# A change to a kernel

A Trainium2 kernel in Tile. Each change is traced through the code before it is run; then its result is given, and at the end why.

## The inputs

From the reference program:

~~~python
D_MODEL = 1024
BATCH = 1
SEQ = 1024
DEPTH = 1
MIX_WIDTH = D_MODEL
N_MIXERS = 4
GROUP_WIDTH = MIX_WIDTH // N_MIXERS
HEADS_PER_GROUP = 4
HEAD_DIM = GROUP_WIDTH // HEADS_PER_GROUP
SGU_CHUNK = 128
SC_WIDTH = 3
DN_CONV_WIDTH = 4
DN_CHUNK = 64
GLA_CHUNK = 64
GLA_GATE_RANK = 16
GLA_GATE_TEMP = 16.0
D_FF = ((8 * D_MODEL // 3 + 255) // 256) * 256
EPS = 1e-6
_G = GROUP_WIDTH
_H = HEADS_PER_GROUP
IN_SPLITS = (_G, _G,
             _G, _G, _G,
             _G, _G, _G, _H, _H, _G,
             _G, _G, _G, GLA_GATE_RANK, _G)
IN_COLS = sum(IN_SPLITS)
kernel_name = "hybrid_sgu_shortconv_gdn_gla"
_first_inputs = setup_inputs
_narrow_inputs = setup_inputs
~~~

The reference program's inputs, by name, type and shape:

~~~text
x: float32 [1, 1024, 1024]
norm1_w: float32 [1, 1024]
w_in: float32 [1, 1024, 3352]
sgu_ln_w: float32 [1, 256]
sgu_ln_b: float32 [1, 256]
sgu_w_spatial: float32 [1, 4, 128, 128]
sgu_b_spatial: float32 [1, 4, 128]
sc_conv_w: float32 [1, 3, 256]
dn_conv_w: float32 [1, 4, 768]
dn_a_log: float32 [1, 4]
dn_dt_bias: float32 [1, 4]
dn_norm_w: float32 [1, 64]
gla_w_gate2: float32 [1, 16, 256]
gla_gate_bias: float32 [1, 256]
gla_norm_w: float32 [1, 64]
w_out: float32 [1, 1024, 1024]
norm2_w: float32 [1, 1024]
w_gate_up: float32 [1, 1024, 5632]
w_down: float32 [1, 2816, 1024]
final_norm_w: float32 [1024]
~~~

## The kernel

This version passes the check below. Parts that the changes do not touch are left out, as marked.

~~~python
from contextlib import ExitStack
import concourse.bass as bass
import concourse.tile as tile
from concourse import mybir
from concourse._compat import with_exitstack
from concourse.masks import make_identity
F32 = mybir.dt.float32
F32R = mybir.dt.float32r
BF16 = mybir.dt.bfloat16
I32 = mybir.dt.int32
AF = mybir.ActivationFunctionType
ALU = mybir.AluOpType
AX = mybir.AxisListType
P = 128
T = 1024
HT = 512
KT = 8
NF = 22
EPS = 1e-6
NTM = 280
GG = (2.0, 1.5, 1.5)
GA = (3.0, 3.0)
GD = (4.0, 1.5, 1.5)
GN = (1.5, 2.5, 1.0)
GC = (4.0, 6.0, 6.0, 3.0)
GK = (1.0, 3.0, 2.0, 1.0)
GI = (6.0, 48.0)
GM = (4.0, 2.0, 2.0, 1.0, 1.0)
GS = (1.28, 1.28)
GP = (2.0,)
GO = (1.28, 2.5, 1.28)
@with_exitstack
def trunk_kernel(ctx: ExitStack, tc: tile.TileContext, A: dict, dump=None):
    nc = tc.nc
    mm = nc.tensor.matmul
    act = nc.scalar.activation
    V = nc.vector
    G = nc.gpsimd
    MUL, ADD, SUB, MAX, MIN = ALU.mult, ALU.add, ALU.subtract, ALU.max, ALU.min
    cp = ctx.enter_context(tc.tile_pool(name="cp", bufs=1))
    sb = ctx.enter_context(tc.tile_pool(name="sb", bufs=1))
    ps = ctx.enter_context(tc.tile_pool(name="ps", bufs=4, space=bass.MemoryType.PSUM))
    dr = ctx.enter_context(tc.tile_pool(name="dr", bufs=1, space=bass.MemoryType.DRAM))
    uid = [0]
    def nm(s):
        uid[0] += 1
        return f"{s}_{uid[0]}"
    def psg():
        return ps.tile([P, HT], F32, tag="g", name=nm("psg"), bufs=4)
    def psm():
        return ps.tile([P, HT], F32, tag="m", name=nm("psm"), bufs=4)
    def tl(shape, tag, bufs=1, dt=F32):
        return sb.tile(shape, dt, tag=tag, name=nm(tag), bufs=bufs)
    def dmp(name, ap):
        if dump is not None and name in dump:
            nc.gpsimd.dma_start(out=dump[name], in_=ap)
    def S(i, shape, dt=F32):
        return sb.tile(shape, dt, tag=f"S{i}", name=nm(f"S{i}"), bufs=1)
    cA = cp.tile([P, 126], F32, name="cA")
    nc.scalar.dma_start(out=cA, in_=A["cA"])
    w1c, w2c, wfc = cA[:, 0:8], cA[:, 8:16], cA[:, 16:24]
    scw = cA[:, 24:30]
    dnw = cA[:, 30:54]
    glb = cA[:, 54:56]
    dnn, gln = cA[:, 56:57], cA[:, 57:58]
    alog, dtb = cA[:, 58:90], cA[:, 90:122]
    lnw, lnb = cA[:, 122:124], cA[:, 124:126]
    cB = cp.tile([P, 768], F32, name="cB")
    bsp = cB[:, 0:256]
    wsT = cB[:, 256:768]
    g2 = cp.tile([16, 256], F32, name="g2")
    ident = cp.tile([P, P], F32, name="ident")
    make_identity(nc, ident)
    ones = cp.tile([P, P], F32, name="ones")
    G.memset(ones, 1.0)
    bones = cp.tile([P, P], F32, name="bones")
    G.memset(bones, 1.0)
    G.affine_select(out=bones[:, 0:64], in_=bones[:, 0:64], pattern=[[0, 64]], compare_op=ALU.is_ge,
                    fill=0.0, base=63, channel_multiplier=-1)
    G.affine_select(out=bones[:, 64:128], in_=bones[:, 64:128], pattern=[[0, 64]], compare_op=ALU.is_ge,
                    fill=0.0, base=-64, channel_multiplier=1)
    upper = cp.tile([P, P], F32, name="upper")
    G.affine_select(out=upper, in_=bones, pattern=[[1, P]], compare_op=ALU.is_ge,
                    fill=0.0, base=0, channel_multiplier=-1)
    u64 = cp.tile([P, 64], F32, name="u64")
    V.tensor_tensor(u64, upper[:, 0:64], upper[:, 64:128], ADD)
    slow = cp.tile([P, 64], F32, name="slow")
    V.tensor_scalar(slow, u64, 1.0, None, SUB)
    imask = cp.tile([P, 64], I32, name="imask")
    V.tensor_copy(imask, u64)
    m64 = cp.tile([P, 256], BF16, name="m64")
    G.memset(m64, 1.0)
    G.memset(m64[:, 0:256:64], 0.0)
    hsel = cp.tile([P, 4], F32, name="hsel")
    V.tensor_scalar(hsel[:, 0:2], bones[:, 0:65:64], 1.0 / 64, None, MUL)
    V.tensor_scalar(hsel[:, 2:4], bones[:, 0:65:64], 64.0 * EPS, None, MUL)
    one1 = ones[:, 0:1]
    def rsqrt(out, ssum, scale, eps, n):
        v = tl([P, n], "rv", 1)
        V.tensor_scalar(v, ssum, scale, eps, MUL, ADD)
        t = tl([P, n], "rt", 1)
        act(t, v, AF.Sqrt)
        r = tl([P, n], "rr", 1)
        V.reciprocal(r, t)
        V.tensor_tensor(t, r, r, MUL)
        V.tensor_tensor(t, t, v, MUL)
        V.tensor_scalar(t, t, -0.5, 1.5, MUL, ADD)
        V.tensor_tensor(out, r, t, MUL)
    def tok_sums(p, src, n):
        for i in range(n):
            mm(p[:, i:i + 1], lhsT=src[:, i * P:(i + 1) * P], rhs=one1, start=True, stop=True)
    def spread(p, r, n):
        for i in range(n):
            dg = tl([P, P], "Sst", 2)
            V.tensor_scalar(dg, ident, r[:, i:i + 1], None, MUL)
            mm(p[:, i * P:(i + 1) * P], lhsT=ones, rhs=dg, start=True, stop=True)
    def wtile(src, nk, ncol):
        n = nk * ncol
        raw = tl([P, n], "wr", 3)
        nc.sync.dma_start(out=raw, in_=src)
        hi = tl([P, n], "wh", 4, F32R)
        act(hi, raw, AF.Copy)
        lo = tl([P, n], "wl", 4, F32R)
        V.tensor_tensor(lo, raw, hi.bitcast(F32), SUB)
        return lambda k: (hi[:, k * ncol:(k + 1) * ncol], lo[:, k * ncol:(k + 1) * ncol])
    def wcol(src):
        a = wtile(src[:, 0:512], 4, P)
        b = wtile(src[:, 512:1024], 4, P)
        return lambda k: a(k) if k < 4 else b(k - 4)
    def mm3(out, w, hi, lo, start, stop):
        mm(out, lhsT=w[0], rhs=hi, start=start, stop=False)
        mm(out, lhsT=w[0], rhs=lo, start=False, stop=False)
        mm(out, lhsT=w[1], rhs=hi, start=False, stop=stop)
    def hs(h):
        return slice(h * HT, (h + 1) * HT)
    def big():
        return tl([P, KT, HT], "big", 4, F32R)
    xh, xl = [], []
    for _ in range(2):
        xh.append(big())
        xl.append(big())
    acc = tl([P, T], "yA")
    def tmw(k):
        return wtile(A["w_tm1"][:, k * NTM:(k + 1) * NTM], 1, NTM)
    pt0 = [psm(), psm(), psm(), psg()]
    pu0 = [psg(), psg()]
    def mm_tm(p, xhk, xlk, w, k):
        hi, lo = w
        mm(p[:, 0:NTM], lhsT=xhk, rhs=hi, start=k == 0, stop=False)
        mm(p[:, 0:NTM], lhsT=xhk, rhs=lo, start=False, stop=False)
        mm(p[:, 0:NTM], lhsT=xlk, rhs=hi, start=False, stop=k == KT - 1)
    wu0 = None
    for k in range(KT):
        xk = tl([P, T], "t4", 3)
        for h in range(2):
            nc.sync.dma_start(out=xk[:, hs(h)], in_=A["x"][k * P:(k + 1) * P, hs(h)])
        wt = tmw(k)
        if k % 4 == 0:
            wu0 = wtile(A["w_in"][0][:, k * P:(k + 4) * P], 4, P)
        for h in range(2):
            act(xh[h][:, k, :], xk[:, hs(h)], AF.Copy, scale=w1c[:, k:k + 1])
            V.scalar_tensor_tensor(xl[h][:, k, :], xk[:, hs(h)], w1c[:, k:k + 1],
                                   xh[h][:, k, :].bitcast(F32), MUL, SUB)
        if k == 0:
            act(acc, xk, AF.Square)
        else:
            sq = tl([P, T], "praw", 2)
            act(sq, xk, AF.Square)
            G.tensor_tensor(acc, acc, sq, ADD)
        for ii in range(4):
            o = ii * P
# ... lines 172 to 177 left out
    G.affine_select(out=wsT3, in_=wsT3, pattern=[[0, 4], [1, P]], compare_op=ALU.is_ge,
                    fill=0.0, base=0, channel_multiplier=-1)
    rstdb = cp.tile([P, T], F32, name="rstdb")
    rstdc = cp.tile([P, 8], F32, name="rstdc")
# ... lines 182 to 188 left out
    pend, queue, done = [], [], set()
    class Col:
        def __init__(self, name, load, steps):
            self.name, self.load, self.steps = name, load, steps
            self.w = self.it = None
        def prep(self):
            if self.w is None:
                self.w = self.load()
    def flush():
        while pend:
            pend.pop(0)()
    def step():
        c = queue[0]
        c.prep()
        if c.it is None:
            c.it = c.steps(c.w)
        if next(c.it, None) is None:
            queue.pop(0)
            pend.append(lambda: done.add(c.name))
            return False
        return True
    def fill(us):
        n = max(1, round(us / 0.64))
        old = pend[:]
        del pend[:]
        for i in range(n):
            while queue and not step():
                pass
            if i == min(n - 1, 3):
                for f in old:
                    f()
                old = []
        for f in old:
            f()
    def need(name):
        while name not in done:
            if queue and any(c.name == name for c in queue):
                step()
                if len(pend) > 3:
                    pend.pop(0)()
            else:
                flush()
                assert name in done, name
        flush()
    def col_in(name, j, evac, post=None):
        def steps(w):
            for h in range(2):
                p = psg()
                for k in range(KT):
                    mm3(p, w(k), xh[h][:, k, :], xl[h][:, k, :], k == 0, k == KT - 1)
                    if h == 0 and k == 5 and len(queue) > 1:
                        queue[1].prep()
                    if k < KT - 1:
                        yield 1
                pend.append(lambda h=h, p=p: evac(h, p))
                yield 1
            if post is not None:
                pend.append(post)
        queue.append(Col(name, lambda: wcol(A["w_in"][j]), steps))
    def ev_scale(get, off=0):
        def f(h, p):
            dst = get() if callable(get) else get
            V.tensor_tensor(dst[:, off + h * HT:off + (h + 1) * HT], p, rstdb[:, hs(h)], MUL)
        return f
    def lazy(make):
        box = []
        def get():
            if not box:
                box.append(make())
            return box[0]
        return get
    half = [slice(0, 64), slice(64, 128)]
    def bc64(t):
        return t.unsqueeze(2).broadcast_to([P, 32, 64])
    def bcu(t, n=32):
        return t.unsqueeze(1).broadcast_to([P, n, 64])
    def v3(t):
        return t.rearrange("p (n t) -> p n t", t=64)
    def tny(n=32):
        return tl([P, n], "tn32", 14)
    def by_pos(dst, src, n, gap=0.0):
        for g in range(n // 4):
            p = psm()
            for q in range(4):
                nc.tensor.transpose(p[0:64, q * P:(q + 1) * P], src(4 * g + q), ident)
            pv = p[0:64].rearrange("p (n r d) -> p r n d", r=2, d=64)
            for hr in range(2):
                act(dst[half[hr], 4 * g:4 * g + 4, :], pv[:, hr], AF.Copy)
            if gap:
                fill(gap)
# ... lines 279 to 282 left out
    def ev_tm1(i, p):
        rs1 = rstdc[:, i:i + 1]
        act(abg[:, i, :], p[:, 256:280], AF.Copy, scale=rs1)
        act(va[:, i, :], p[:, 0:256], AF.Gelu_apprx_tanh, scale=rs1)
        st = tl([P, 6], "st6", 2)
        V.bn_stats(st, va[:, i, :])
        V.bn_aggr(mv[:, i, :], st)
# ... lines 290 to 349 left out
    dab = dr.tile([8, T], F32, name="dab")
# ... lines 351 to 374 left out
    qs = tl([P, 8, 4], "qs")
    def c_input(kind, hp):
        def make():
            t = tl([P, T + 3], "praw", 2)
            G.memset(t[:, 0:3], 0.0)
            return t
# ... lines 381 to 472 left out
    hs4 = cB[0:4, 0:256]
    def onorm(o, h, nw, qsum, gap):
        sq = tl([P, 2, HT], "t4", 3)
        act(sq, o[:, :, hs(h)], AF.Square)
        fill(gap[0])
        p = psm()
        for i in range(4):
            for hp in range(2):
                c = 4 * i + 2 * hp
                mm(p[:, c:c + 2], lhsT=sq[:, hp, i * P:(i + 1) * P], rhs=hsel[:, 0:2], start=True, stop=True)
        rr = tl([P, 16], "rn", 2)
        if qsum is None:
            rsqrt(rr, p[:, 0:16], 1.0, EPS, 16)
        else:
            v = tl([P, 16], "rn", 2)
            V.tensor_tensor(v, p[:, 0:16], qsum[:, 4 * h:4 * h + 4, :].rearrange("p i r -> p (i r)"), ADD)
            rsqrt(rr, v, 1.0, 0.0, 16)
        fill(gap[1])
        pT = psm()
        for i in range(4):
            nc.tensor.transpose(pT[0:4, i * P:(i + 1) * P], rr[:, 4 * i:4 * i + 4], ident)
        row = tl([4, HT], "t4", 3)
        act(row, pT[0:4, :], AF.Copy)
        fill(gap[2])
        for hp in range(2):
            rb = psm()
            mm(rb, lhsT=hs4[:, hp * P:(hp + 1) * P], rhs=row, start=True, stop=True)
            V.scalar_tensor_tensor(o[:, hp, hs(h)], o[:, hp, hs(h)], nw, rb, MUL, MUL)
    def zcol(name, j, z, post=None):
        def p2():
            act(z(), z(), AF.Silu)
            if post is not None:
                post()
        col_in(name, j, ev_scale(z), p2)
# ... lines 507 to 510 left out
    G.affine_select(out=h4v, in_=h4v, pattern=[[-2, 2], [-1, 2], [0, 64]], compare_op=ALU.is_equal,
                    fill=0.0, base=0, channel_multiplier=1)
# ... lines 513 to 528 left out
    act(ue, ue, AF.Exp, scale=-1.0)
# ... lines 530 to 563 left out
    dgr = dr.tile([32, P], F32, name="dgr")
    nc.scalar.dma_start(out=dgr, in_=grow)
    Em = S(4, [P, 32, 64])
    EG = S(5, [P, 32, 64])
# ... lines 568 to 579 left out
    def b_mix(hp):
        tb = lazy(lambda: tl([P, T], "t4", 3))
        col_in(f"b_c{hp}", 14 + 3 * hp, ev_scale(tb))
        def make():
            t = tl([P, T + 3], "praw", 2)
            G.memset(t[:, 0:2], 0.0)
            return t
# ... lines 587 to 590 left out
        def ev_ch(h, p):
            t, ch = tb(), cb()
            V.tensor_tensor(t[:, hs(h)], t[:, hs(h)], rstdb[:, hs(h)], MUL)
            V.tensor_tensor(ch[:, 2 + h * HT:2 + (h + 1) * HT], p, t[:, hs(h)], MUL)
        def post():
            ch = cb()
            act(y, ch[:, 0:T], AF.Copy, scale=w[:, 0:1])
            for i in (1, 2):
                V.scalar_tensor_tensor(y, ch[:, i:i + T], w[:, i:i + 1], y, MUL, ADD)
            V.tensor_tensor(y, y, rstdb, MUL)
        col_in(f"b_h{hp}", 15 + 3 * hp, ev_ch, post)
        def ev_y(h, p):
            V.tensor_tensor(y[:, hs(h)], y[:, hs(h)], p, MUL)
        col_in(f"b_b{hp}", 16 + 3 * hp, ev_y, lambda: dmp(f"y{2 + hp}", y))
    yB = tl([P, 2, T], "yB")
    b_mix(0)
    for h in range(2):
        onorm(oD, h, gln, None, GN)
    def zD(hp):
        z = lazy(lambda: tl([P, T], "t4", 3))
        def post():
            V.tensor_tensor(yt[6 + hp], yt[6 + hp], z(), MUL)
            dmp(f"y{6 + hp}", yt[6 + hp])
        zcol(f"d_z{hp}", 20 + hp, z, post)
    for hp in range(2):
        zD(hp)
    b_mix(1)
    zc = [lazy(lambda: tl([P, T], "praw", 2)) for _ in range(2)]
    def load_z():
        w = [wcol(A["w_in"][22 + hp]) for hp in range(2)]
        return lambda hp, k: w[hp](k)
    def steps_z(w):
        for h in range(2):
            for hp in range(2):
                p = psg()
                for k in range(KT):
                    mm3(p, w(hp, k), xh[h][:, k, :], xl[h][:, k, :], k == 0, k == KT - 1)
                    if k < KT - 1:
                        yield 1
                def evac(h=h, hp=hp, p=p):
                    z = zc[hp]()
                    V.tensor_tensor(z[:, hs(h)], p, rstdb[:, hs(h)], MUL)
                    act(z[:, hs(h)], z[:, hs(h)], AF.Silu)
                pend.append(evac)
                if hp == 0:
                    yield 1
            if h == 0:
                yield 1
    queue.append(Col("c_z", load_z, steps_z))
    need("c01")
    need("c11")
    dmp("kq0", kq[0])
    ktok = S(7, [P, 32, 64])
    by_pos(ktok, lambda u: kq[u // 16][:, u % 16, 0, :], 32, GK[0])
    ks = tny()
    for g in range(2):
        sq = tl([P, 16, 64], "t4", 3)
        act(sq, ktok[:, 16 * g:16 * g + 16, :], AF.Square)
        V.tensor_reduce(ks[:, 16 * g:16 * g + 16], sq, axis=AX.X, op=ADD)
    rk = tny()
    rsqrt(rk, ks, 1.0, EPS, 32)
    br = tny()
    V.tensor_tensor(br, beta, rk, MUL)
# ... lines 654 to 656 left out
    L = S(6, [P, 32, 64])
# ... lines 658 to 676 left out
    dL = dr.tile([2, 2, 32, 32, 32], F32, name="dL")
# ... lines 678 to 688 left out
    dmp("attnT", attnT)
    need("c20")
    need("c21")
    vtok = S(2, [P, 32, 64])
    vc = vch()
    by_pos(vtok, lambda u: vc[:, u // 16, (u % 16) * 64:(u % 16 + 1) * 64], 32, GK[3])
    LT = S(1, [P, 2, 32, 32])
    Lb, TT = LT[:, 0], LT[:, 1]
    XT = S(3, [P, 2, 1024])
# ... lines 698 to 707 left out
    TN = XT[:, 1].rearrange("p (a b) -> p a b", b=32)
    V.tensor_copy(TN, TT.rearrange("p c j -> p j c"))
    dT = dr.tile([2, 2, 32, 32, 32], F32, name="dT")
    dA = dr.tile([2, 2, 32, 32, 32], F32, name="dA")
# ... lines 712 to 714 left out
    AY = S(3, [P, 2, 32, 32])
    Ai, Yb = AY[:, 0], AY[:, 1]
    for r in range(2):
# ... lines 718 to 722 left out
        G.memset(Ti[r * 64 + 32:r * 64 + 64, :, 0:32], 0.0)
    need("c_z")
    mh, ml = [], []
    order = [0, 1, 2, 3, 6, 7]
    for h in range(2):
        mh.append(big())
        ml.append(big())
        for kt in order:
            act(mh[h][:, kt, :], yt[kt][:, hs(h)], AF.Copy)
            V.tensor_tensor(ml[h][:, kt, :], yt[kt][:, hs(h)], mh[h][:, kt, :].bitcast(F32), SUB)
    x2 = []
    def x_tile(t):
        g = len(x2) // 2
        G.dma_start(out=t, in_=A["x"][g * 256:(g + 1) * 256, :].rearrange("(a p) t -> p a t", p=P))
        x2.extend([t[:, 0, :], t[:, 1, :]])
    x_tile(tl([P, 2, T], "yA"))
    x_tile(tl([P, 2, T], "yB"))
    x_tile(S(8, [P, 2, T]))
    def col_out(ct):
        def load():
            a = wtile(A["w_out"][ct][:, 0:512], 4, P)
            b = wtile(A["w_out"][ct][:, 512:768], 2, P)
            return lambda q: a(q) if q < 4 else b(q - 4)
        def steps(w):
            for h in range(2):
                p = psg()
                for q, kt in enumerate(order):
                    mm3(p, w(q), mh[h][:, kt, :], ml[h][:, kt, :], q == 0, q == 5)
                    if h == 0 and q == 4 and len(queue) > 1:
                        queue[1].prep()
                    if q < 5:
                        yield 1
                def evac(h=h, p=p):
                    xs = x2[ct][:, hs(h)]
                    V.tensor_tensor(xs, p, xs, ADD)
                pend.append(evac)
                yield 1
        queue.append(Col(f"o{ct}", load, steps))
    for ct in range(8):
        col_out(ct)
    fill(GM[0])
    for g in range(2):
        p = psm()
        for q in range(16):
            u = 16 * g + q
            for r in range(2):
                lo, hi = r * 64, r * 64 + 32
                mm(p[lo:hi, q * 32:q * 32 + 32], lhsT=L[hi:hi + 32, u, 0:32], rhs=Ti[hi:hi + 32, u, 32:64],
                   start=True, stop=True, tile_position=(hi, lo))
        for r in range(2):
            act(Yb[r * 64:r * 64 + 32, 16 * g:16 * g + 16, :].rearrange("p u c -> p (u c)"),
                p[r * 64:r * 64 + 32, :], AF.Copy)
    fill(GM[1])
    for g in range(2):
        p = psm()
        for q in range(16):
            u = 16 * g + q
            for r in range(2):
                lo, hi = r * 64, r * 64 + 32
                mm(p[lo:hi, q * 32:q * 32 + 32], lhsT=Ai[lo:hi, u, :], rhs=Yb[lo:hi, u, :],
                   start=True, stop=True, tile_position=(lo, lo))
        for r in range(2):
            act(Ti[r * 64:r * 64 + 32, 16 * g:16 * g + 16, 32:64],
                p[r * 64:r * 64 + 32, :].rearrange("p (u c) -> p u c", c=32), AF.Copy)
    dmp("Ti", Ti)
    TV = S(3, [P, 32, 64])
# ... lines 789 to 791 left out
    def units(dst, lh, rh):
        for g in range(4):
            p = psm()
            for q in range(8):
                for r in half:
                    mm(p[r, q * 64:(q + 1) * 64], lhsT=lh[r, 8 * g + q, :], rhs=rh[r, 8 * g + q, :],
                       start=True, stop=True)
            act(dst[:, 8 * g:8 * g + 8, :].rearrange("p u c -> p (u c)"), p, AF.Copy)
    units(us, TV, vtok)
    V.tensor_tensor(Ti, Ti, bc64(nbeg), MUL)
    wT = S(3, [P, 32, 64])
    fill(GM[3])
    units(wT, ktok, Ti)
    V.tensor_tensor(ktok, ktok, bc64(kds), MUL)
    x_tile(S(1, [P, 2, T]))
    dmp("wT", wT)
    dmp("us", us)
    fill(GM[4])
    def split_c(h):
        for hp in range(2):
            y = oC[:, hp, hs(h)]
            V.tensor_tensor(y, y, zc[hp]()[:, hs(h)], MUL)
            act(mh[h][:, 4 + hp, :], y, AF.Copy)
            V.tensor_tensor(ml[h][:, 4 + hp, :], y, mh[h][:, 4 + hp, :].bitcast(F32), SUB)
    oC = S(2, [P, 2, T])
    usv = us.rearrange("p (a n) c -> p a n c", a=2)
    Sst = None
    for n in range(16):
        if n % 4 == 0:
            po = psm()
            pov = po.rearrange("p (a q c) -> p a q c", a=2, q=4)
        if n == 0:
            vn = usv[:, :, 0, :]
        else:
            vn = tl([P, 2, 64], "vn", 2)
            pv = psm()
            for hp in range(2):
                for r in half:
                    mm(pv[r, hp * 64:(hp + 1) * 64], lhsT=wT[r, hp * 16 + n, :], rhs=Sst[r, hp, :],
                       start=True, stop=True)
            V.tensor_tensor(vn, pv[:, 0:P].rearrange("p (a e) -> p a e", a=2), usv[:, :, n, :], ADD)
            fill(GS[0])
        if n < 15:
            Sn = tl([P, 2, 64], "Sst", 2)
# ... lines 836 to 840 left out
            for hp in range(2):
                if n == 0:
                    V.tensor_copy(Sn[:, hp, :], p2[:, hp * 64:(hp + 1) * 64])
                else:
                    V.scalar_tensor_tensor(Sn[:, hp, :], Sst[:, hp, :], decC[:, hp * 16 + n:hp * 16 + n + 1],
                                           p2[:, hp * 64:(hp + 1) * 64], MUL, ADD)
        for hp in range(2):
            for r in half:
                o = pov[r, hp, n % 4, :]
                if n > 0:
                    mm(o, lhsT=Sst[r, hp, :], rhs=qg[r, hp * 16 + n, :], start=True, stop=False)
                mm(o, lhsT=vn[r, hp, :], rhs=attnT[r, hp * 16 + n, :], start=n == 0, stop=True)
        fill(GS[1])
        if n % 4 == 3:
            act(oC[:, :, (n // 4) * 256:(n // 4 + 1) * 256], po.rearrange("p (a t) -> p a t", a=2), AF.Copy)
        if n < 15:
            Sst = Sn
        if n == 8:
            onorm(oC, 0, dnn, qs, GO)
            split_c(0)
    dmp("oC", oC)
    acc2 = cB[:, 256:768]
    xd = dr.tile([T, T], F32, name="xd")
    def col_out2(h, j):
        def steps(w):
            for c in range(2):
                ct = j + 4 * c
                p = psg()
                for i in range(2):
                    mm3(p, w(2 * c + i), mh[h][:, 4 + i, :], ml[h][:, 4 + i, :], i == 0, i == 1)
                    if i == 0:
                        yield 1
                if c == 1 and len(queue) > 1:
                    queue[1].prep()
                def evac(ct=ct, p=p):
                    xs = x2[ct][:, hs(h)]
                    V.tensor_tensor(xs, p, xs, ADD)
                    if ct == 0:
                        act(acc2, xs, AF.Square)
                    else:
                        sq = tl([P, HT], "t4", 3)
                        act(sq, xs, AF.Square)
                        G.tensor_tensor(acc2, acc2, sq, ADD)
                    nc.scalar.dma_start(out=xd[ct * P:(ct + 1) * P, hs(h)], in_=xs)
                pend.append(evac)
                if c == 0:
                    yield 1
        queue.append(Col(f"p{h}{j}", lambda: wtile(A["w_out2"][j], 4, P), steps))
    def stats(h):
        p = psm()
        tok_sums(p, acc2, 4)
        r4 = tl([P, 4], "r4", 2)
        rsqrt(r4, p[:, 0:4], 1.0 / T, EPS, 4)
        rr = psm()
        spread(rr, r4, 4)
        act(rstdb[:, hs(h)], rr, AF.Copy)
    for j in range(4):
        col_out2(0, j)
    onorm(oC, 1, dnn, qs, GO)
    split_c(1)
    need("p03")
    for j in range(4):
        col_out2(1, j)
    fill(GP[0])
    stats(0)
    hh, hl = big(), big()
    B = {}
    def split_h0(k):
        xs = x2[k][:, hs(0)]
        act(hh[:, k, :], xs, AF.Copy, scale=w2c[:, k:k + 1])
        V.scalar_tensor_tensor(hl[:, k, :], xs, w2c[:, k:k + 1], hh[:, k, :].bitcast(F32), MUL, SUB)
    for k in range(KT):
        fill(1.28)
        split_h0(k)
    need("p13")
    B["1"] = hh[:, 0:4, :], hl[:, 0:4, :]
    B["2"] = hh[:, 4:8, :], hl[:, 4:8, :]
    def mmp(p, w, b):
        for k in range(4):
            c = slice(k * P, (k + 1) * P)
            mm3(p, (w[0][:, c], w[1][:, c]), B[b][0][:, k, :], B[b][1][:, k, :], k == 0, k == 3)
    ring = [0, None, 4]
    def entry():
        i = ring[0] % ring[2]
        ring[0] += 1
        if i < 4:
            return tl([P, HT], "wh", 4, F32R), tl([P, HT], "wl", 4, F32R)
        if i % 2 == 0:
            ring[1] = tl([P, 2, 2, HT], ("yA", "yB")[(i - 4) // 2], 1, F32R)
        return ring[1][:, i % 2, 0, :], ring[1][:, i % 2, 1, :]
    def split_w(raw):
        hi, lo = entry()
        act(hi, raw, AF.Copy)
        V.tensor_tensor(lo, raw, hi.bitcast(F32), SUB)
        return hi, lo
    NPRE = 2
    p1s, nb, sv = {}, [0], {}
    def bank():
        nb[0] += 1
        return psg() if nb[0] % 2 else psm()
    def copy_p1(f, p):
        p1s[f] = tl([P, HT], "t2", 2)
        act(p1s[f], p, AF.Copy)
    def pair(tag, n):
        return tl([P, T + 3] if tag == "praw" else [P, T], tag, n)[:, 0:T].rearrange("p (a c) -> p a c", a=2)
    def add_c11(f, p):
        sv[f] = [pair("t4", 3)]
        s0 = sv[f][0][:, 0]
        V.tensor_tensor(s0, p, p1s[f], ADD)
        G.tensor_tensor(s0, s0, rstdb[:, hs(0)], MUL)
        act(s0, s0, AF.Silu)
    pre = []
    for f in range(NPRE):
        raw = tl([P, HT], "wr", 3)
        nc.sync.dma_start(out=raw, in_=A["w_gu"][2 * f][:, 0:HT])
        a11 = split_w(raw)
        raw = tl([P, HT], "wr", 3)
        nc.sync.dma_start(out=raw, in_=A["w_gu"][2 * f][:, HT:T])
        pre.append((a11, split_w(raw)))
    for f in range(NPRE):
        p = bank()
        mmp(p, pre[f][0], "1")
        copy_p1(f, p)
    def tparts(n, tags):
        if n in B:
            return B[n]
        if len(tags) == 1:
            t = big()
            B[n] = t[:, 0:4, :], t[:, 4:8, :]
        else:
            B[n] = S(tags[0], [P, 4, HT], F32R), S(tags[1], [P, 4, HT], F32R)
        return B[n]
    def put(n, tags, j, raw, scale=None):
        hi, lo = tparts(n, tags)
        if scale is None:
            act(hi[:, j, :], raw, AF.Copy)
            V.tensor_tensor(lo[:, j, :], raw, hi[:, j, :].bitcast(F32), SUB)
        else:
            act(hi[:, j, :], raw, AF.Copy, scale=scale)
            V.scalar_tensor_tensor(lo[:, j, :], raw, scale, hi[:, j, :].bitcast(F32), MUL, SUB)
    for j in range(4):
        wa, wb = w2c[:, j:j + 1], w2c[:, j + 4:j + 5]
        b12, t = tl([P, HT], "t4", 3), tl([P, HT], "t4", 3)
        act(b12, x2[j][:, hs(1)], AF.Copy, scale=wa)
        V.scalar_tensor_tensor(b12, x2[j][:, hs(0)], wa, b12, MUL, SUB)
        V.scalar_tensor_tensor(t, x2[j + 4][:, hs(1)], wb, b12, MUL, ADD)
        put("T2", (5, 6), j, t)
        put("T1", (3, 4), j, b12, -1.0)
        V.scalar_tensor_tensor(t, x2[j + 4][:, hs(0)], wb, t, MUL, SUB)
        put("T4", (7, 2), j, t)
    for f in range(NPRE):
        p = bank()
        mmp(p, pre[f][1], "2")
        pre[f] = p
    stats(1)
    raws = {}
    def load_raw(f):
        if f < NPRE:
            tag = ("praw", "t4")[f]
            shape = ([P, T + 3], [P, T])[f]
            g, u = [tl(shape, tag, 2 + f)[:, 0:T].rearrange("p (a c) -> p a c", a=2) for _ in range(2)]
        else:
            t = S((1, 8)[f % 2], [P, 2, 2, HT])
            g, u = t[:, 0], t[:, 1]
        nc.sync.dma_start(out=g, in_=A["w_gu"][2 * f].rearrange("p (a c) -> p a c", a=2))
        nc.sync.dma_start(out=u, in_=A["w_gu"][2 * f + 1].rearrange("p (a c) -> p a c", a=2))
        s1 = tl([P, HT], "wr", 3)
        raws[f] = {"A11": g[:, 0], "A12": g[:, 1], "A21": u[:, 0], "A22": u[:, 1], "S1": s1}
    def sums(f):
        r = raws[f]
        G.tensor_tensor(r["S1"], r["A21"], r["A22"], ADD)
        r["S2"] = r["A11"]
        r["S3"] = r["A21"]
        G.tensor_tensor(r["S3"], r["A11"], r["A21"], SUB)
        return r
    def sums2(f):
        r = raws[f]
        G.tensor_tensor(r["S2"], r["S1"], r["A11"], SUB)
    def sums3(f):
        r = raws[f]
        r["S4"] = r["A12"]
        G.tensor_tensor(r["S4"], r["A12"], r["S2"], SUB)
    full = [("A11", "1"), ("S2", "T2"), ("S1", "T1"), ("A22", "T4"), ("S3", "T3"), ("A12", "2"), ("S4", "22")]
    seq = []
    for f in range(NF):
        seq += [(f,) + q for q in full if f >= NPRE or q[0] not in ("A11", "A12")]
    ws = {}
    def prep(i):
        if i >= len(seq):
            return
        f, a = seq[i][:2]
        if f not in raws:
            load_raw(f)
        r = raws[f]
        first = a == ("A11" if f >= NPRE else "S2")
        if first:
            if f >= NPRE:
                ws[i] = split_w(r["A11"])
            sums(f)
            sums2(f)
            if f < NPRE:
                sums3(f)
                ws[i] = split_w(r["S2"])
            if f + 1 < NF and f >= NPRE - 1:
                load_raw(f + 1)
            return
        ws[i] = split_w(r[a])
        if a == "A12":
            sums3(f)
    actd = dr.tile([NF * P, T], F32, name="actd")
    later = []
    def finish(f, s, v):
        for h in range(2):
            V.tensor_tensor(v[:, h, :], v[:, h, :], s[:, h, :], MUL)
        nc.scalar.dma_start(out=actd[f * P:(f + 1) * P, :].rearrange("p (a c) -> p a c", a=2), in_=v)
    u23, pk = {}, {}
    def combine(f, a, p):
        if a == "A11":
            copy_p1(f, p)
        elif a == "S2":
            if f < NPRE:
                add_c11(f, pre[f])
            u23[f] = pair("praw", 2)
            V.tensor_tensor(u23[f][:, 0], p, p1s[f], ADD)
        elif a in ("S1", "A22"):
            pk[a] = p
        elif a == "S3":
            u2, u3 = u23[f][:, 0], u23[f][:, 1]
            v = pair("t4", 3)
            V.tensor_tensor(u3, p, u2, ADD)
            V.tensor_tensor(v[:, 1], pk["S1"], u3, ADD)
            V.tensor_tensor(v[:, 0], pk["A22"], u3, ADD)
            V.tensor_tensor(u2, pk["S1"], u2, ADD)
            for h in (1, 0):
                G.tensor_tensor(v[:, h], v[:, h], rstdb[:, hs(h)], MUL)
            sv[f, 1] = v
        elif a == "A12":
            add_c11(f, p)
        elif a == "S4":
            s, v = sv[f][0], sv[f, 1]
            V.tensor_tensor(s[:, 1], p, u23[f][:, 0], ADD)
            G.tensor_tensor(s[:, 1], s[:, 1], rstdb[:, hs(1)], MUL)
            act(s[:, 1], s[:, 1], AF.Silu)
            later.append((f, s, v))
    load_raw(0)
    LOOK = 3
    for i in range(LOOK):
        prep(i)
    for j in range(4):
        wa, wb = w2c[:, j:j + 1], w2c[:, j + 4:j + 5]
        t = tl([P, HT], "t4", 3)
        act(t, x2[j][:, hs(1)], AF.Copy, scale=wa)
        V.scalar_tensor_tensor(t, x2[j + 4][:, hs(1)], wb, t, MUL, SUB)
        put("T3", (0,), j, t)
        put("22", (0,), j, x2[j + 4][:, hs(1)], wb)
    done_i = LOOK
    for i, (f, a, b) in enumerate(seq):
        if f == NPRE and a == "A11":
            ring[2] = 8
            ring[0] = 0
        p = bank()
        mmp(p, ws.pop(i), b)
        look = LOOK if f < NPRE else 6
        while done_i <= i + look:
            prep(done_i)
            done_i += 1
        combine(f, a, p)
        if later and (a == "S1" or f == NF - 1 and a == "S4"):
            finish(*later.pop(0))
    for x in later:
        finish(*x)
    wds = {}
    slots = [5, 6, 3, 4, 7, 2, "c", "c", "a", "a", "b", "b"]
    bigt = {}
    def wd_tile(f):
        if f < 12:
            t = slots[f]
            if isinstance(t, int):
                return S(t, [P, 2, T], F32R)
            if t not in bigt:
                bigt[t] = tl([P, 2, 2, T], "big", 4, F32R)
                return bigt[t][:, 0]
            return bigt[t][:, 1]
        return tl([P, 2, T], ("yA", "yB", "S1", "S8")[f % 4], 1, F32R)
    def load_wd(f):
        t = wd_tile(f)
        raw = tl([P, T], "t4", 3)
        nc.sync.dma_start(out=raw, in_=A["w_down"][f * P:(f + 1) * P, :])
        act(t[:, 0, :], raw, AF.Copy)
        V.tensor_tensor(t[:, 1, :], raw, t[:, 0, :].bitcast(F32), SUB)
        wds[f] = t
    def load_act(f, h):
        raw = tl([P, HT], "wr", 3)
        nc.sync.dma_start(out=raw, in_=actd[f * P:(f + 1) * P, hs(h)])
        hi, lo = tl([P, HT], "wh", 4, F32R), tl([P, HT], "wl", 4, F32R)
        act(hi, raw, AF.Copy)
        V.tensor_tensor(lo, raw, hi.bitcast(F32), SUB)
        return hi, lo
    def down(p, ct, f, a, t, start, stop):
        c = slice(ct * P, (ct + 1) * P)
        mm3(p[:, t], (wds[f][:, 0, c], wds[f][:, 1, c]), a[0][:, t], a[1][:, t], start, stop)
    def resid(p, ct, t, xo, acc, eng):
        n = t.stop - t.start
        xs = xo[:, ct, t]
        V.tensor_tensor(xs, p[:, t], xs, ADD)
        if ct == 0:
            act(acc[:, 0:n], xs, AF.Square)
        else:
            sq = tl([P, HT], "praw", 2)
            act(sq[:, 0:n], xs, AF.Square)
            eng.tensor_tensor(acc[:, 0:n], acc[:, 0:n], sq[:, 0:n], ADD)
    def final(h, t, xo, acc, pa, pb):
        n = (t.stop - t.start) // P
        tok_sums(pa, acc, n)
        r4 = tl([P, 4], "r4", 2)
        rsqrt(r4[:, 0:n], pa[:, 0:n], 1.0 / T, EPS, n)
        spread(pb, r4, n)
        o = h * HT
        for ct in range(8):
            xs = xo[:, ct, t]
            V.scalar_tensor_tensor(xs, pb[:, 0:n * P], wfc[:, ct:ct + 1], xs, MUL, MUL)
            if ct % 4 == 3:
                nc.sync.dma_start(out=A["out"][(ct - 3) * P:(ct + 1) * P, o + t.start:o + t.stop].rearrange("(a p) t -> p a t", p=P),
                                  in_=xo[:, ct - 3:ct + 1, t])
    allt = slice(0, HT)
    order1 = [18, 19, 20, 21] + list(range(18))
    def residual(h):
        xo = tl([P, KT, HT], "big", 4)
        G.dma_start(out=xo, in_=xd[:, hs(h)].rearrange("(a p) t -> p a t", p=P))
        return xo
    load_wd(0)
    nxt = load_act(0, 0)
    pd = [psg() for _ in range(4)] + [psm() for _ in range(4)]
    xo = None
    for f in range(NF):
        a = nxt
        if f + 1 < NF:
            load_wd(f + 1)
            nxt = load_act(f + 1, 0)
        if f == 12:
            xo = residual(0)
        for ct in range(8):
            down(pd[ct], ct, f, a, allt, f == 0, f == NF - 1)
    acc = tl([P, HT], "t2", 2)
    first = [load_act(f, 1) for f in order1[:4]]
    for ct in range(8):
        resid(pd[ct], ct, allt, xo, acc, G)
    pe = [psg() for _ in range(4)] + [psm() for _ in range(2)]
    for q in range(4):
        for ct in range(6):
# ... lines 1191 to 1193 left out
    for ct in (6, 7):
# ... lines 1195 to 1202 left out
        for ct in range(8):
            down(pe[ct], ct, f, a, allt, False, q == 18)
    tail = []
    for q in range(19, 22):
        load_wd(order1[q])
        tail.append(load_act(order1[q], 1))
    for ct in range(8):
        V.tensor_tensor(xo[:, ct, :], pe[ct], xo[:, ct, :], ADD)
    parts = [slice(0, 256), slice(256, 512)]
    accs = []
    for i, t in enumerate(parts):
        accs.append(tl([P, HT], "t2", 2))
        for ct in range(8):
            p = psg()
            for q in range(19, 22):
                down(p, ct, order1[q], tail[q - 19], t, q == 19, q == 21)
            resid(p, ct, t, xo, accs[i], G if i == 0 or ct < 6 else V)
            if i == 1 and ct == 2:
                final(1, parts[0], xo, accs[0], psm(), psm())
    final(1, parts[1], xo, accs[1], psm(), psm())
def layout(inputs):
    import numpy as np
# ... lines 1225 to 1232 left out
    W = f["w_in"][0]
    def cols(n):
        o, w = off[n]
        return W[:, o:o + w]
    def tile2(n, j):
        return cols(n)[:, j * P:(j + 1) * P]
    def pack(w):
        return w.reshape(KT, P, -1).transpose(1, 0, 2).reshape(P, -1)
    order = [("a_u", 0), ("a_u", 1)]
# ... lines 1242 to 1263 left out
    def chan(v, n):
        return v.reshape(n, P).T
    parts = [chan(f["norm1_w"][0], 8), chan(f["norm2_w"][0], 8), chan(f["final_norm_w"], 8)]
# ... lines 1267 to 1271 left out
    parts += [np.tile(f["dn_norm_w"][0], 2)[:, None], np.tile(f["gla_norm_w"][0], 2)[:, None]]
# ... lines 1273 to 1282 left out
def kernel(**inputs):
# ... lines 1284 to 1288 left out
    A = {}
    for name, a in arrays.items():
        A[name] = nc.dram_tensor(name, a.shape, mybir.dt.from_np(a.dtype), kind="ExternalInput").ap()
    A["out"] = nc.dram_tensor("out", (T, T), F32, kind="ExternalOutput").ap()
# ... lines 1293 to 1297 left out
~~~

## The check

Each version is built for the chip and then run in the instruction-level simulator with its race detector on. The run must end, and the outputs must be finite and agree with the reference within bounds. A version can fail by a data race, a semaphore race, a deadlock, NaN or inf, wrong values, a read of memory that it has not written, or a refusal by the build. The simulator fills memory that was never written with NaN and refuses most reads of bytes that still belong to an earlier tile. Tile gives a tile its slot at its first write; tiles of one tag take their slots in the order in which the code first writes them, while other ready work may be reordered; a deadlock over slots is found when the kernel is built. The race detector takes semaphore waits and drains, with what follows from them, as order. Queue order serves between TensorE's matmuls and transposes, except in the row-tile case below; on another engine it does not order a compute instruction's write after an earlier compute instruction's read, whatever the distance. It also counts as data races, when nothing orders them, two engines on one PSUM bank and 32-partition quadrant, reads included; two matmuls from different row tiles of one tiling mode into one bank and quadrant; and two Pool instructions in which different Q7 cores both read or both write the same 16 partitions, the cores being counted from each operand's start partition. A wait on an engine's compute instruction covers its earlier compute instructions. Most reads of SBUF or PSUM bytes last written under another tensor's name are refused, padding included.

## Change 1, to the kernel above

~~~diff
--- before.py
+++ after.py
@@ -26,9 +26,11 @@
 GK = (1.0, 3.0, 2.0, 1.0)
 GI = (6.0, 48.0)
 GM = (4.0, 2.0, 2.0, 1.0, 1.0)
-GS = (1.28, 1.28)
+GS = (0.64, 1.28)
 GP = (2.0,)
 GO = (1.28, 2.5, 1.28)
+NQ = 2
+GO2 = (1.28, 2.5, 1.28)
 @with_exitstack
 def trunk_kernel(ctx: ExitStack, tc: tile.TileContext, A: dict, dump=None):
     nc = tc.nc
@@ -738,28 +740,28 @@
     x_tile(tl([P, 2, T], "yA"))
     x_tile(tl([P, 2, T], "yB"))
     x_tile(S(8, [P, 2, T]))
-    def col_out(ct):
+    def col_out(h, ct):
         def load():
             a = wtile(A["w_out"][ct][:, 0:512], 4, P)
             b = wtile(A["w_out"][ct][:, 512:768], 2, P)
             return lambda q: a(q) if q < 4 else b(q - 4)
         def steps(w):
-            for h in range(2):
-                p = psg()
-                for q, kt in enumerate(order):
-                    mm3(p, w(q), mh[h][:, kt, :], ml[h][:, kt, :], q == 0, q == 5)
-                    if h == 0 and q == 4 and len(queue) > 1:
-                        queue[1].prep()
-                    if q < 5:
-                        yield 1
-                def evac(h=h, p=p):
-                    xs = x2[ct][:, hs(h)]
-                    V.tensor_tensor(xs, p, xs, ADD)
-                pend.append(evac)
-                yield 1
-        queue.append(Col(f"o{ct}", load, steps))
+            p = psg()
+            for q, kt in enumerate(order):
+                mm3(p, w(q), mh[h][:, kt, :], ml[h][:, kt, :], q == 0, q == 5)
+                if q == 3 and len(queue) > 1:
+                    queue[1].prep()
+                if q < 5:
+                    yield 1
+            def evac():
+                xs = x2[ct][:, hs(h)]
+                V.tensor_tensor(xs, p, xs, ADD)
+            pend.append(evac)
+        queue.append(Col(f"o{h}{ct}", load, steps))
     for ct in range(8):
-        col_out(ct)
+        col_out(0, ct)
+    for ct in (0, 4, 1, 5, 2, 6, 3, 7):
+        col_out(1, ct)
     fill(GM[0])
     for g in range(2):
         p = psm()
@@ -813,6 +815,49 @@
             V.tensor_tensor(y, y, zc[hp]()[:, hs(h)], MUL)
             act(mh[h][:, 4 + hp, :], y, AF.Copy)
             V.tensor_tensor(ml[h][:, 4 + hp, :], y, mh[h][:, 4 + hp, :].bitcast(F32), SUB)
+    acc2 = cB[:, 256:768]
+    xd = dr.tile([T, T], F32, name="xd")
+    def col_out2(h, j, at=None):
+        def steps(w):
+            for c in range(2):
+                ct = j + 4 * c
+                p = psg()
+                for i in range(2):
+                    mm3(p, w(2 * c + i), mh[h][:, 4 + i, :], ml[h][:, 4 + i, :], i == 0, i == 1)
+                    if i == 0:
+                        yield 1
+                if c == 1 and len(queue) > 1:
+                    queue[1].prep()
+                def evac(ct=ct, p=p):
+                    xs = x2[ct][:, hs(h)]
+                    V.tensor_tensor(xs, p, xs, ADD)
+                    if ct == 0:
+                        act(acc2, xs, AF.Square)
+                    else:
+                        sq = tl([P, HT], "t4", 3)
+                        act(sq, xs, AF.Square)
+                        G.tensor_tensor(acc2, acc2, sq, ADD)
+                    nc.scalar.dma_start(out=xd[ct * P:(ct + 1) * P, hs(h)], in_=xs)
+                pend.append(evac)
+                if c == 0:
+                    yield 1
+        queue.insert(len(queue) if at is None else at, Col(f"p{h}{j}", lambda: wtile(A["w_out2"][j], 4, P), steps))
+    def stats(h):
+        p = psm()
+        tok_sums(p, acc2, 4)
+        r4 = tl([P, 4], "r4", 2)
+        rsqrt(r4, p[:, 0:4], 1.0 / T, EPS, 4)
+        rr = psm()
+        spread(rr, r4, 4)
+        act(rstdb[:, hs(h)], rr, AF.Copy)
+    hh = []
+    def split_h0(k):
+        if not hh:
+            hh.extend([big(), big()])
+        xs = x2[k][:, hs(0)]
+        act(hh[0][:, k, :], xs, AF.Copy, scale=w2c[:, k:k + 1])
+        V.scalar_tensor_tensor(hh[1][:, k, :], xs, w2c[:, k:k + 1], hh[0][:, k, :].bitcast(F32), MUL, SUB)
+    trickle = [lambda k=k: split_h0(k) for k in range(KT)]
     oC = S(2, [P, 2, T])
     usv = us.rearrange("p (a n) c -> p a n c", a=2)
     Sst = None
@@ -858,63 +903,26 @@
         if n == 8:
             onorm(oC, 0, dnn, qs, GO)
             split_c(0)
+            at = max(min(len(queue), NQ), len(queue) - 8)
+            for j in range(4):
+                col_out2(0, j, at + j)
+        if n > 8 and "p03" in done and trickle:
+            trickle.pop(0)()
     dmp("oC", oC)
-    acc2 = cB[:, 256:768]
-    xd = dr.tile([T, T], F32, name="xd")
-    def col_out2(h, j):
-        def steps(w):
-            for c in range(2):
-                ct = j + 4 * c
-                p = psg()
-                for i in range(2):
-                    mm3(p, w(2 * c + i), mh[h][:, 4 + i, :], ml[h][:, 4 + i, :], i == 0, i == 1)
-                    if i == 0:
-                        yield 1
-                if c == 1 and len(queue) > 1:
-                    queue[1].prep()
-                def evac(ct=ct, p=p):
-                    xs = x2[ct][:, hs(h)]
-                    V.tensor_tensor(xs, p, xs, ADD)
-                    if ct == 0:
-                        act(acc2, xs, AF.Square)
-                    else:
-                        sq = tl([P, HT], "t4", 3)
-                        act(sq, xs, AF.Square)
-                        G.tensor_tensor(acc2, acc2, sq, ADD)
-                    nc.scalar.dma_start(out=xd[ct * P:(ct + 1) * P, hs(h)], in_=xs)
-                pend.append(evac)
-                if c == 0:
-                    yield 1
-        queue.append(Col(f"p{h}{j}", lambda: wtile(A["w_out2"][j], 4, P), steps))
-    def stats(h):
-        p = psm()
-        tok_sums(p, acc2, 4)
-        r4 = tl([P, 4], "r4", 2)
-        rsqrt(r4, p[:, 0:4], 1.0 / T, EPS, 4)
-        rr = psm()
-        spread(rr, r4, 4)
-        act(rstdb[:, hs(h)], rr, AF.Copy)
+    need("p03")
+    onorm(oC, 1, dnn, qs, GO2)
+    split_c(1)
+    while trickle:
+        trickle.pop(0)()
+        fill(0.64)
+    stats(0)
+    names = [c.name for c in queue]
     for j in range(4):
-        col_out2(0, j)
-    onorm(oC, 1, dnn, qs, GO)
-    split_c(1)
-    need("p03")
-    for j in range(4):
-        col_out2(1, j)
-    fill(GP[0])
-    stats(0)
-    hh, hl = big(), big()
-    B = {}
-    def split_h0(k):
-        xs = x2[k][:, hs(0)]
-        act(hh[:, k, :], xs, AF.Copy, scale=w2c[:, k:k + 1])
-        V.scalar_tensor_tensor(hl[:, k, :], xs, w2c[:, k:k + 1], hh[:, k, :].bitcast(F32), MUL, SUB)
-    for k in range(KT):
-        fill(1.28)
-        split_h0(k)
-    need("p13")
-    B["1"] = hh[:, 0:4, :], hl[:, 0:4, :]
-    B["2"] = hh[:, 4:8, :], hl[:, 4:8, :]
+        at = [i for i, n in enumerate(names) if n in (f"o1{j}", f"o1{j + 4}")]
+        at = at[-1] + 1 if at else 0
+        col_out2(1, j, at)
+        names.insert(at, f"p1{j}")
+    B = {"1": (hh[0][:, 0:4, :], hh[1][:, 0:4, :]), "2": (hh[0][:, 4:8, :], hh[1][:, 4:8, :])}
     def mmp(p, w, b):
         for k in range(4):
             c = slice(k * P, (k + 1) * P)
@@ -957,50 +965,67 @@
         raw = tl([P, HT], "wr", 3)
         nc.sync.dma_start(out=raw, in_=A["w_gu"][2 * f][:, HT:T])
         pre.append((a11, split_w(raw)))
-    for f in range(NPRE):
+    def parts(n, tags=None):
+        if n not in B:
+            if tags is None:
+                t = big()
+                B[n] = t[:, 0:4, :], t[:, 4:8, :]
+            else:
+                B[n] = S(tags[0], [P, 4, HT], F32R), S(tags[1], [P, 4, HT], F32R)
+        return B[n]
+    def lo_part(eng, lo, raw, hi):
+        eng.tensor_tensor(lo, raw, hi.bitcast(F32), SUB)
+    def sums_b(j):
+        wa, wb = w2c[:, j:j + 1], w2c[:, j + 4:j + 5]
+        t = pair("t4", 3)
+        act(t[:, 0], x2[j][:, hs(1)], AF.Copy, scale=wa)
+        V.scalar_tensor_tensor(t[:, 0], x2[j][:, hs(0)], wa, t[:, 0], MUL, SUB)
+        V.scalar_tensor_tensor(t[:, 1], x2[j + 4][:, hs(1)], wb, t[:, 0], MUL, ADD)
+        h2, l2 = parts("T2", (5, 6))
+        h1, l1 = parts("T1", (3, 4))
+        h4, l4 = parts("T4", (7, 2))
+        act(h2[:, j, :], t[:, 1], AF.Copy)
+        lo_part(V, l2[:, j, :], t[:, 1], h2[:, j, :])
+        act(h1[:, j, :], t[:, 0], AF.Copy, scale=-1.0)
+        V.scalar_tensor_tensor(l1[:, j, :], t[:, 0], -1.0, h1[:, j, :].bitcast(F32), MUL, SUB)
+        V.scalar_tensor_tensor(t[:, 1], x2[j + 4][:, hs(0)], wb, t[:, 1], MUL, SUB)
+        act(h4[:, j, :], t[:, 1], AF.Copy)
+        lo_part(V, l4[:, j, :], t[:, 1], h4[:, j, :])
+    def sums_b2(j):
+        wa, wb = w2c[:, j:j + 1], w2c[:, j + 4:j + 5]
+        t = pair("t4", 3)
+        act(t[:, 0], x2[j][:, hs(1)], AF.Copy, scale=wa)
+        act(t[:, 1], x2[j + 4][:, hs(1)], AF.Copy, scale=wb)
+        (V, G)[j % 2].tensor_tensor(t[:, 0], t[:, 1], t[:, 0], SUB)
+        h3, l3 = parts("T3")
+        h, l = parts("22")
+        act(h[:, j, :], t[:, 1], AF.Copy)
+        lo_part(G, l[:, j, :], t[:, 1], h[:, j, :])
+        act(h3[:, j, :], t[:, 0], AF.Copy)
+        lo_part(V, l3[:, j, :], t[:, 0], h3[:, j, :])
+    def pre_mm(f, q):
         p = bank()
-        mmp(p, pre[f][0], "1")
-        copy_p1(f, p)
-    def tparts(n, tags):
-        if n in B:
-            return B[n]
-        if len(tags) == 1:
-            t = big()
-            B[n] = t[:, 0:4, :], t[:, 4:8, :]
+        mmp(p, pre[f][q], "12"[q])
+        if q == 0:
+            copy_p1(f, p)
         else:
-            B[n] = S(tags[0], [P, 4, HT], F32R), S(tags[1], [P, 4, HT], F32R)
-        return B[n]
-    def put(n, tags, j, raw, scale=None):
-        hi, lo = tparts(n, tags)
-        if scale is None:
-            act(hi[:, j, :], raw, AF.Copy)
-            V.tensor_tensor(lo[:, j, :], raw, hi[:, j, :].bitcast(F32), SUB)
-        else:
-            act(hi[:, j, :], raw, AF.Copy, scale=scale)
-            V.scalar_tensor_tensor(lo[:, j, :], raw, scale, hi[:, j, :].bitcast(F32), MUL, SUB)
+            pre[f] = p
     for j in range(4):
-        wa, wb = w2c[:, j:j + 1], w2c[:, j + 4:j + 5]
-        b12, t = tl([P, HT], "t4", 3), tl([P, HT], "t4", 3)
-        act(b12, x2[j][:, hs(1)], AF.Copy, scale=wa)
-        V.scalar_tensor_tensor(b12, x2[j][:, hs(0)], wa, b12, MUL, SUB)
-        V.scalar_tensor_tensor(t, x2[j + 4][:, hs(1)], wb, b12, MUL, ADD)
-        put("T2", (5, 6), j, t)
-        put("T1", (3, 4), j, b12, -1.0)
-        V.scalar_tensor_tensor(t, x2[j + 4][:, hs(0)], wb, t, MUL, SUB)
-        put("T4", (7, 2), j, t)
-    for f in range(NPRE):
-        p = bank()
-        mmp(p, pre[f][1], "2")
-        pre[f] = p
-    stats(1)
+        need(f"p1{j}")
+        if j == 3:
+            pre_mm(0, 0)
+            pre_mm(1, 0)
+        sums_b(j)
+    pre_mm(0, 1)
+    pre_mm(1, 1)
+    for j in range(4):
+        sums_b2(j)
     raws = {}
     def load_raw(f):
-        if f < NPRE:
-            tag = ("praw", "t4")[f]
-            shape = ([P, T + 3], [P, T])[f]
-            g, u = [tl(shape, tag, 2 + f)[:, 0:T].rearrange("p (a c) -> p a c", a=2) for _ in range(2)]
+        if f == 0:
+            g, u = pair("praw", 2), pair("praw", 2)
         else:
-            t = S((1, 8)[f % 2], [P, 2, 2, HT])
+            t = S((8, 1)[f % 2], [P, 2, 2, HT])
             g, u = t[:, 0], t[:, 1]
         nc.sync.dma_start(out=g, in_=A["w_gu"][2 * f].rearrange("p (a c) -> p a c", a=2))
         nc.sync.dma_start(out=u, in_=A["w_gu"][2 * f + 1].rearrange("p (a c) -> p a c", a=2))
@@ -1041,7 +1066,7 @@
             if f < NPRE:
                 sums3(f)
                 ws[i] = split_w(r["S2"])
-            if f + 1 < NF and f >= NPRE - 1:
+            if f + 1 < NF:
                 load_raw(f + 1)
             return
         ws[i] = split_w(r[a])
@@ -1086,13 +1111,7 @@
     LOOK = 3
     for i in range(LOOK):
         prep(i)
-    for j in range(4):
-        wa, wb = w2c[:, j:j + 1], w2c[:, j + 4:j + 5]
-        t = tl([P, HT], "t4", 3)
-        act(t, x2[j][:, hs(1)], AF.Copy, scale=wa)
-        V.scalar_tensor_tensor(t, x2[j + 4][:, hs(1)], wb, t, MUL, SUB)
-        put("T3", (0,), j, t)
-        put("22", (0,), j, x2[j + 4][:, hs(1)], wb)
+    stats(1)
     done_i = LOOK
     for i, (f, a, b) in enumerate(seq):
         if f == NPRE and a == "A11":
~~~

### Trace

1. Hunks in order.
 - `GS[0]` goes from 1.28 to 0.64; `NQ` and `GO2` are added.
 - `col_out(h, ct)` is now one column per half: one `psg` bank, 5 yields, prep of `queue[1]` at `q == 3`. Order is o00..o07, then o10, o14, o11, o15, o12, o16, o13, o17.
 - `acc2`, `xd`, `col_out2(h, j, at)`, `stats` and `split_h0` move ahead of the loop. `hh` is made lazily in tag "big".
 - p00..p03 are inserted into the queue at n == 8, with `trickle` from n > 8.
 - After the loop come `need("p03")`, `onorm(oC, 1)`, the trickle fills, `stats(0)` and p10..p13 inserted by `names`.
 - The four `pre` weight splits (tags "wr", "wh", "wl") keep their text, but no longer follow a `need("p13")`.
 - `sums_b`, `sums_b2` and `pre_mm` replace `put` and its loops; `load_raw` changes tags; `stats(1)` moves later.

2. Fill trips, with `n = max(1, round(us / 0.64))`. GM 4, 2, 2, 1, 1 gives 6, 3, 3, 2, 2 = 16; the GM[2] call is in left-out lines and is taken as present. Loop n=0 gives 2, and n=1..8 give 1+2 each, so 26. `onorm(oC, 0)` gives 2+4+2 = 8. That totals 50. A column gives 5 yields, and its completion falls through to the next column within one trip. After 50 trips nine columns are popped and o14 has used its fifth yield.

3. Queue at n == 8: o14, o11, o15, o12, o16, o13, o17, length 7. `at = max(min(7, 2), -1) = 2`. p00..p03 follow o11, which is already prepped. All o0x are complete, so x2 half 0 gets its o-part before its p-part. Can p00 want weights while o14 and o11 hold all four "wh" slots? It is loaded at o14's or o11's end at the earliest, so this insertion closes.

4. n=9..15 give 21 trips. Trip 1 ends o14 and starts o11 (trips 1-5). p00..p03 have 3 yields each, trips 6-17. Trip 18 ends p03 and starts o15. The `done.add` runs in n=15's first fill, so one trickle element runs at n=15. Is `hh` legal there? All readers of `mh[0]`, `ml[0]` (o0x, p0x) are already emitted, and the evacs precede the `done` marker in `pend`. The two "big" slots can be released.

5. `onorm(oC, 1)` with GO2 gives 8 trips and the remaining 7 trickle elements give 7 more. The total is 50+21+8+7 = 86. Subtracting p0's 12 leaves 74 o-yields, which is 14 full columns and 4 yields of the fifteenth. The queue is [o13 with q=0..3 issued, o17]. At `q == 3`, before the fourth yield, `queue[1].prep()` has loaded o17.

6. `stats(0)` reads `acc2` before any p1 column writes it, and `hs4 = cB[0:4, 0:256]` does not overlap `cB[:, 256:768]`. No trouble here.

7. Insertion of p1 columns, names = [o13, o17]. j=0: neither o10 nor o14 is present, so `at = 0`. j=1: `at = 0` again, in front of p10. j=2: `at = 0` again. j=3: after o17. The queue becomes p12, p11, p10, o13, o17, p13. What does that do to `acc2`? `if ct == 0: act(acc2, xs, AF.Square)` is in p10. p12 and p11 add ct 2, 6, 1, 5 to the stale half-0 sum, then p10 overwrites it. `stats(1)` would see ct 0, 4, 3, 7 only, about half the sum of squares. The half-1 scale would come out near 1.4 times too large. That is a certain value fault if the program runs.

8. Weight slots. "wh" has 4 bufs. o13 holds a and b, and o17 holds a and b. o13's a has no reader left (q 0..3 issued); o13's b waits for q=4, 5; both of o17's are unread.

9. The next "wh" writers in code order are the `pre` loop: `a11 = split_w(raw)` and `split_w(raw)` for f=0 and 1, four tiles through `entry()` with i < 4. Only afterwards comes `need("p10")`, which calls `step()`, whose `c.prep()` writes p12's "wh" tile. Tiles of one tag are first written in code order, so p12's weights come after all four pre tiles.

10. Can the pre tiles get four slots? pre[0][0] takes o13's a. pre[0][1] can take o13's b, since o13's remaining matmuls use an already open bank and may be scheduled early. pre[1][0] then needs a slot of o17, or of pre[0][0] or pre[0][1].

11. Can o17's matmuls run early? They write `p = psg()`, a "g" tile whose first write in code follows the "g" tiles of p12, p11 and p10 (two each). p12's first "g" write is `mm3(p, w(...), ...)`, which needs p12's weights. o17 is therefore behind p12.

12. Can pre[0][0] or pre[0][1] be released early? `pre_mm(0, 0)` calls `bank()` with nb=1, a `psg`; `pre_mm(0, 1)` has nb=3, again a `psg`. Both first writes are behind p12's in tag "g". The `psm` calls, `pre_mm(1, 0)` and `pre_mm(1, 1)`, could run out of turn, but they read pre[1][0] and pre[1][1], the very tiles without slots.

13. The cycle: pre[1][0] waits for a "wh" slot; the holders are o17's two tiles and pre[0]'s two; the readers of all four wait for p12's "g" tile; p12's matmul waits for its "wh" tile; that write is behind pre[1][0]. "wl" has the same counts and the same cycle. Queue reordering does not open it, since each edge is a slot, a tag order or a read of data that must first be written.

14. Does this rest on the unseen GM[2] fill? Without its 3 trips, o13 stands at yield 1 and o17 is not prepped. Step 7's order fault would remain, since o12 and o16 would already be gone. The left-out lines cannot be judged further.

15. Remaining places. `pair("t4", 3)` has three slots with short lives. `sums_b2` gives GpSimd SBUF operands only, which respects the PSUM rule of the Trainium skill's "PSUM — Partial Sum Buffer". `load_raw(1)` uses S1, which holds x2[6..7], after `sums_b2`'s last read in code. f=2 uses S8 likewise, after x2[4..5]. None shows a further failure.

16. Weighing: two faults stand. The slot cycle between the hoisted `pre` splits and the unfinished o17/p12 columns is met at build. The `acc2` overwrite would appear only in a run. The forecast is a deadlock over slots, with wrong values as the runner-up if the scheduler escaped it.

Verdict before the run: it deadlocks (chance of passing: 4 in 100).

### Result

The version deadlocked.

~~~text
DeadlockException: Deadlock detected!
Tile S8_879_5198 (needed by I-5199, InstDMACopy from kernel.py::1030) is waiting for a slot of tag 'S8' of pool 'sb' (bufs=1); all of that tag's slots are held by S8_531_3382.
Tile S1_852_5095 (needed by I-5096, InstDMACopy from kernel.py::1030) is waiting for a slot of tag 'S1' of pool 'sb' (bufs=1); all of that tag's slots are held by S1_574_3775.
Tile wh_792_4786 (needed by I-4788, InstActivation from kernel.py::941) is waiting for a slot of tag 'wh' of pool 'sb' (bufs=4); all of that tag's slots are held by wh_770_4732, wh_773_4738, wh_786_4774, wh_789_4780.
Tile wr_802_4816 (needed by I-4817, InstDMACopy from kernel.py::122) is waiting for a slot of tag 'wr' of pool 'sb' (bufs=3); all of that tag's slots are held by wr_791_4784, wr_794_4790, wr_797_4796.
If the tiles on a line above must be live at the same time, raise bufs= for their tag or give some of them another tag.
  line 1312, in kernel: with tile.TileContext(nc) as tc:
~~~

## Trying a fix

Steps 9 to 13 found it: wh_792 is pre[1][0], waiting behind wh_770 and wh_773 of o17 and wh_786 and wh_789 of pre[0]; wr_802 and the S8 and S1 loads follow. Splits belong after `need("p13")`; step 7's order p12, p11, p10 needs `p1{j - 1}` too.

~~~diff
--- before.py
+++ after.py
@@ -919,5 +919,5 @@
     names = [c.name for c in queue]
     for j in range(4):
-        at = [i for i, n in enumerate(names) if n in (f"o1{j}", f"o1{j + 4}")]
+        at = [i for i, n in enumerate(names) if n in (f"o1{j}", f"o1{j + 4}", f"p1{j - 1}")]
         at = at[-1] + 1 if at else 0
         col_out2(1, j, at)
@@ -959,5 +959,5 @@
         act(s0, s0, AF.Silu)
     pre = []
-    for f in range(NPRE):
+    def load_pre(f):
         raw = tl([P, HT], "wr", 3)
         nc.sync.dma_start(out=raw, in_=A["w_gu"][2 * f][:, 0:HT])
@@ -1014,4 +1014,6 @@
         need(f"p1{j}")
         if j == 3:
+            load_pre(0)
+            load_pre(1)
             pre_mm(0, 0)
             pre_mm(1, 0)
~~~

The queue becomes p10, p11, p12, o13, o17, p13, and no column needs weights after the four splits. p10 can take the "wh" slot of o13's spent first tile, and p11 and p12 follow as slots free. p10 now starts the half-1 sum in `acc2`. Risks are o13's bank staying open across three columns, and faults that the deadlock hid, such as GpSimd writing F32R tiles in `sums_b2`. Both look smaller than the cured faults. Chance of passing: 84 in 100.

The patched version passed the check.

The run confirms that the patched version builds and its values pass; it was not run on a chip. It does not confirm any hunk alone, nor that the old p1 order gave wrong values. The patch cures the slot cycle for the check, and p1 columns stay interleaved. It gives up loading and splitting pre[0] and pre[1] ahead of the p1 columns. The printed code shows no other place to mend.

## Why change 1 failed

Two rules of the check decide the case: a tile gets its slot at its first write, and tiles of one tag are first written in code order. Before the change, `need("p13")` stood ahead of the `pre` loop and drained the queue. No column then held unread weights or still had weights to load when the four splits were written.

On a chip. The build stops while the instructions are being ordered, so no program exists and nothing reaches a chip.

The trace in hindsight. Steps 8 to 13 decided it. Step 3 is false in "loaded at o14's or o11's end at the earliest": p00 becomes `queue[1]` once o14 is popped and is prepped at o11's `q == 3`, before o11's end. The trips recount to 50, 71, 79 and 86, and 74 = 14 × 5 + 4. Steps 2 and 5 rested on a GM[2] fill in left-out lines; holders that match a prepped o17 support it. Step 14 miscounts its own case: without the 3 trips p03 ends only in the last trip of n=15, all eight trickle elements run after the loop, and 84 - 12 = 72 leaves o13 at yield 2, not 1; o17 is still not prepped, so its conclusion stands. Step 13's "wl" cycle is not named by the message. Step 7's `acc2` overwrite was never reached by a run; the patched version lacks it, since its order is p10, p11, p12, o13, o17, p13.

To carry over. When a change removes a drain of queued work before a block that allocates from the same tag, list the tiles prepped but unread, and check whether their readers' PSUM banks come, in tag order, behind work whose own tiles follow the block.
